# A change to a kernel

A Trainium2 kernel in Tile for eight cores. Each change is traced through the code before it is run; then its result is given, and at the end why.

## The inputs

From the reference program:

~~~python
D_MODEL = 1024
BATCH = 1
SEQ = 512
DEPTH = 1
PLE_DIM = 256
D_FF = 4 * D_MODEL
EPS = 1e-6
RET_HEADS = 4
RET_DK = 128
RET_DV = 256
RET_CHUNK = 128
RET_QK = RET_HEADS * RET_DK
RET_V = RET_HEADS * RET_DV
ATT_PATTERNS = ((128, 1), (512, 4), (2048, 16))
N_GROUPS = len(ATT_PATTERNS)
ATT_HEADS = 4
ATT_HD = 128
ATT_W = ATT_HEADS * ATT_HD
ROPE_THETA = 10000.0
N_BRANCH = 2
IN_SIZES = (RET_QK, RET_QK, RET_V, RET_V,
            N_GROUPS * ATT_W, N_GROUPS * ATT_W, N_GROUPS * ATT_W,
            N_BRANCH * D_MODEL)
D_IN = int(sum(IN_SIZES))
IN_OFFSETS = tuple(int(o) for o in np.cumsum(IN_SIZES)[:-1])
kernel_name = "hybrid_gated_retention_dilated_attn_block"
_drawn_inputs = setup_float32
def setup_float32(seed: int = 0) -> dict:
    key = jax.random.key(0)
    ks = jax.random.split(key, 20)
    f32 = jnp.float32
    def nrm(k, shape, scale):
        return jax.random.normal(k, shape, f32) * scale
    def gain(k, shape):
        return 1.0 + 0.02 * jax.random.normal(k, shape, f32)
    return {
        "x": nrm(ks[0], (BATCH, SEQ, D_MODEL), 1.0),
        "p": nrm(ks[1], (DEPTH, BATCH, SEQ, PLE_DIM), 1.0),
        "w_in": nrm(ks[2], (DEPTH, D_MODEL, D_IN), D_MODEL ** -0.5),
        "b_gate": nrm(ks[3], (DEPTH, N_BRANCH * D_MODEL), 0.01),
        "g_mix": gain(ks[4], (DEPTH, D_MODEL)),
        "q_gain": gain(ks[5], (DEPTH, N_GROUPS, ATT_HD)),
        "k_gain": gain(ks[6], (DEPTH, N_GROUPS, ATT_HD)),
        "ret_gn": gain(ks[7], (DEPTH, RET_V)),
        "w_ret_out": nrm(ks[8], (DEPTH, RET_V, D_MODEL), RET_V ** -0.5),
        "w_att_out": nrm(ks[9], (DEPTH, ATT_W, D_MODEL), ATT_W ** -0.5),
        "w_o": nrm(ks[10], (DEPTH, D_MODEL, D_MODEL), D_MODEL ** -0.5),
        "g_mlp": gain(ks[11], (DEPTH, D_MODEL)),
        "w_up": nrm(ks[12], (DEPTH, D_MODEL, D_FF), D_MODEL ** -0.5),
        "w_down": nrm(ks[13], (DEPTH, D_FF, D_MODEL), D_FF ** -0.5),
        "g_ple": gain(ks[14], (DEPTH, D_MODEL)),
        "w_ple_proj": nrm(ks[15], (DEPTH, PLE_DIM, D_MODEL), PLE_DIM ** -0.5),
        "w_ple_gate": nrm(ks[16], (DEPTH, D_MODEL, D_MODEL), D_MODEL ** -0.5),
    }
def setup_float32(seed=0):
    import zlib
    import numpy as np
    out = dict(_drawn_inputs(seed))
    spreads = {}
    factors = {'b_gate': 28.29,
     'g_mix': 4.202,
     'q_gain': 39.781,
     'k_gain': 39.525,
     'ret_gn': 21.755,
     'g_mlp': 12.223,
     'g_ple': 200.0,
     'p': 8.0,
     'w_ple_proj': 8.0,
     'w_ple_gate': 8.0}
    for name, (base, spread) in spreads.items():
        noise = np.random.default_rng([zlib.crc32(name.encode()), seed]).standard_normal(out[name].shape)
        drawn = base * np.exp(spread * noise) if base else spread * noise
        out[name] = __import__('jax').numpy.asarray(drawn.astype(out[name].dtype))
    for name, factor in factors.items():
        out[name] = (out[name] * factor).astype(out[name].dtype)
    return out
def setup_inputs():
    return {k: jnp.asarray(v).astype(jnp.bfloat16) for k, v in setup_float32(0).items()}
~~~

## The kernel

This version passes the check below. Parts that the changes do not touch are left out, as marked.

~~~python
import numpy as np
import concourse.bass as bass
from concourse import mybir
import concourse.tile as tile
BF = mybir.dt.bfloat16
F32 = mybir.dt.float32
A = mybir.ActivationFunctionType
OP = mybir.AluOpType
G8 = [list(range(8))]
EPS = 1e-6
def input_shard_spec():
    eight = ("core_a", "core_b", "hbm")
    return {
        "w_up": (None, None, eight),
        "w_down": (None, eight, None),
    }
def _slots(par):
    return [par, par + 2, 1 - par, 3 - par]
def _tables():
    import ml_dtypes
    bf = ml_dtypes.bfloat16
    t = np.arange(128)
    att_f = 10000.0 ** (-np.arange(0, 128, 2, dtype=np.float32) / 128)
    ret_f = (1.0 / (10000.0 ** np.linspace(0.0, 1.0, 64, dtype=np.float32))).astype(np.float32)
    rope = np.zeros((2, 128, 2, 4, 128), np.float32)
    masks = np.zeros((2, 128, 6, 128), np.float32)
    rmask = np.zeros((2, 128, 4, 128), np.float32)
    gam = np.zeros((8, 128, 6), np.float32)
    x = t[:, None] - t[None, :]
    for par in range(2):
        sl = _slots(par)
        for s, r in enumerate(sl):
            pos = (4 * t + r).astype(np.float32)
            for i, f in enumerate((att_f, ret_f)):
                ang = (pos[:, None] * f[None, :].astype(np.float32)).astype(np.float64)
                c, sn = np.cos(ang), np.sin(ang)
                rope[par, :, i, s] = np.concatenate([c, sn], 1)
        for i, delta in enumerate((0, -1, 1, 2 * par - 1)):
            d = 4 * x + delta
            masks[par, :, i] = np.where((d >= 0) & (d <= 128), 0, -1e30)
        masks[par, :, 4] = np.where(x >= 0, 0, -1e30)
        masks[par, :, 5] = np.where((x >= 0) & (x % 4 == 0), 0, -1e30)
        for i, delta in enumerate((-1, 0, 2 * par - 1, 0)):
            rmask[par, :, i] = (4 * x + delta >= 0).T
        for h in range(4):
            lg = np.log1p(-np.exp2(-5.0 - h))
            for b in range(2):
                gam[2 * h + par, :, b] = np.exp(lg * (4 * t + sl[b]))
            for s in range(4):
                gam[2 * h + par, :, 2 + s] = np.exp(-lg * (4 * t + sl[s])) * 128 ** -0.5
    perm = np.zeros((64, 64), np.float32)
    for q in range(64):
        par, b, t16 = q // 32, (q // 16) % 2, q % 16
        perm[4 * t16 + 2 * b + par, q] = 1
    return (rope.reshape(2, 128, -1), masks.reshape(2, 128, -1).astype(bf),
            rmask.reshape(2, 128, -1).astype(bf), gam, perm.astype(bf))
def kernel(tc, ins, outs):
    nc = tc.nc
    out = outs[0]
    rope_np, mask_np, rmask_np, gam_np, perm_np = _tables()
    rope_d = nc.inline_tensor(rope_np, name="rope_tab")
    mask_d = nc.inline_tensor(mask_np, name="mask_tab")
    rmask_d = nc.inline_tensor(rmask_np, name="rmask_tab")
    gam_d = nc.inline_tensor(gam_np, name="gam_tab")
    import ml_dtypes
    ident_d = nc.inline_tensor(np.eye(128, dtype=np.float32).astype(ml_dtypes.bfloat16), name="ident_tab")
    perm_d = nc.inline_tensor(perm_np, name="perm_tab")
    pid = nc.sync.partition_id()
    par = nc.sync.snap(pid % 2)
    hd = nc.sync.snap(pid // 2)
    from contextlib import ExitStack
    with ExitStack() as ctx:
        pool = ctx.enter_context(tc.sbuf_pool(name="main", bufs=1))
        wk = ctx.enter_context(tc.sbuf_pool(name="wk", bufs=3))
        psp = ctx.enter_context(tc.psum_pool(name="ps", bufs=1))
        def T(shape, dt, name, tag=None):
            return pool.tile(shape, dt, name=name, tag=tag or name)
        def zps(name="z"):
            return psp.tile([128, 512], F32, name=name, tag="z", bufs=4)
        def tps(name="tp"):
            return psp.tile([128, 8, 128], BF, name=name, tag="t", bufs=2)
        def sps(name="s"):
            return psp.tile([128, 1024], F32, name=name, tag="s", bufs=1)
        ld = nc.sync.dma_start
        x = ins["x"][0]
# ... lines 86 to 100 stand in the diff
        resid = [par, par + 2, 1 - par, 3 - par]
        def ld_x(s):
            ld(out=xs[s], in_=xv[:, bass.ds(resid[s], 1), :].rearrange("t o d -> t (o d)"))
        wQ = T([128, 8, 1024], BF, "wQ", "R2")
        wV = T([128, 8, 384], BF, "wV")
        wRVG = T([128, 8, 512], BF, "wRVG", "R3")
        wG = T([128, 8, 256], BF, "wG")
        def ldw(tile_, j, base, width=128, reg=None):
            reg = hd if reg is None else reg
            ld(out=tile_[:, :, j:j + width], in_=w_in[:, :, bass.ds(reg * width + base, width)])
        AQ, AK, AV, GL = 3072, 4608, 6144, 7680
        rope = T([128, 2, 4, 128], F32, "rope", "R4")
# ... lines 113 to 139 stand in the diff
        ld(out=rm4[:].rearrange("p m c -> p (m c)"), in_=rmask_d[bass.ds(par, 1), :, :].rearrange("o p f -> p (o f)"))
        gnb = T([128, 256], BF, "gnb")
        ld(out=gnb[:], in_=ins["ret_gn"][0:1, bass.ds(hd * 256, 256)].broadcast_to([128, 256]))
# ... lines 143 to 148 stand in the diff
        po = T([64, 256], BF, "po")
        ld(out=xo[:], in_=x[bass.ds(pid * 64, 64), :])
        ld(out=po[:], in_=ins["p"][0, 0][bass.ds(pid * 64, 64), :])
        wro = T([128, 8, 1024], BF, "wro")
        wao = T([128, 4, 1024], BF, "wao")
        wo = T([128, 8, 1024], BF, "wo")
        wup = T([128, 8, 512], BF, "wup")
        wdn = T([128, 4, 1024], BF, "wdn")
        def ldbig(tile_, src, n):
            v = src.rearrange("(k p) n -> p k n", p=128)
            for k in range(0, n, 2):
                ld(out=tile_[:, k:k + 2, :], in_=v[:, k:k + 2, :])
        ldbig(wro, ins["w_ret_out"][0], 8)
        ldbig(wao, ins["w_att_out"][0], 4)
        ldbig(wo, ins["w_o"][0], 8)
        epst = T([128, 1], F32, "epst")
        nc.vector.memset(epst[:], EPS)
        mhalf = T([128, 2], F32, "mhalf")
        nc.vector.memset(mhalf[:], -0.5)
        ones = T([128, 128], BF, "ones")
        nc.vector.memset(ones[:], 1.0)
        onesf = T([128, 128], F32, "onesf")
        nc.vector.memset(onesf[:], 1.0)
        nl128 = T([128, 1], F32, "nl128")
        nc.vector.memset(nl128[:], -float(np.log(128.0)))
        st = T([128, 64], F32, "st")
# ... lines 175 to 181 stand in the diff
        nc.vector.tensor_copy(gm[:], vt[:, 0, 0:8])
        hT = T([128, 8, 512], BF, "hT", "R5")
        lnm = T([128, 4], F32, "lnm")
        lnr = T([128, 4], F32, "lnr")
        rho = T([128, 4], F32, "rho")
        rho2 = T([128, 4], F32, "rho2")
        rhoh = T([128, 4], F32, "rhoh")
        identf = T([128, 128], F32, "identf")
        nc.gpsimd.tensor_copy(identf[:], ident[:])
        def x_in(s):
            tp = tps()
            for k in range(8):
                nc.tensor.transpose(tp[:, k, :], xs[s][:, k * 128:(k + 1) * 128], ident[:])
            nc.vector.tensor_tensor(hT[:, :, s * 128:(s + 1) * 128], tp[:], gm[:].unsqueeze(2).broadcast_to([128, 8, 128]), op=OP.mult)
            junk = wk.tile([128, 1024], BF, name="junk", tag="junk", bufs=1)
            nc.scalar.activation(junk[:], xs[s], A.Square, accum_out=st[:, s:s + 1])
            c = slice(s, s + 1)
            nc.scalar.activation(lnm[:, c], st[:, c], A.Ln, scale=1.0 / 1024, bias=epst[:])
            nc.scalar.activation(rho[:, c], lnm[:, c], A.Exp, scale=-0.5)
            nc.scalar.activation(rho2[:, c], lnm[:, c], A.Exp, scale=-1.0, bias=nl128[:])
            nc.gpsimd.tensor_scalar_mul(lnr[:, c], lnm[:, c], -0.5)
        def mm(z, zc, s, w, c0, n):
            for k in range(8):
                nc.tensor.matmul(z[:, zc:zc + n], hT[:, k, s * 128:(s + 1) * 128], w[:, k, c0:c0 + n],
                                 start=(k == 0), stop=(k == 7))
        ss = T([128, 4, 8], F32, "ss")
        rr = T([128, 4, 8], F32, "rr")
        gain_of = [gains[:, 1, 0, :], gains[:, 0, 0, :], gains[:, 0, 1, :], gains[:, 1, 1, :], gains[:, 0, 2, :], gains[:, 1, 2, :]]
        last_norm = [None]
        u2 = lambda ap: ap.rearrange("p j (u c) -> p j u c", u=2)
        def norm_rope(z, parts, C, S):
            n = len(parts)
            for i, (s, j) in enumerate(parts):
                junk = wk.tile([128, 128], BF, name="junk2", tag="junk", bufs=1)
                nc.scalar.activation(junk[:], z[:, i * 128:(i + 1) * 128], A.Square, accum_out=ss[:, s, j:j + 1])
            i = 0
            while i < n:
                s, j = parts[i]
                e = i
                while e < n and parts[e][0] == s:
                    e += 1
                rc_ = rr[:, s, j:j + e - i]
                nc.scalar.activation(rc_, ss[:, s, j:j + e - i], A.Ln, scale=rho2[:, s:s + 1], bias=epst[:])
                last_norm[0] = nc.scalar.activation(rc_, rc_, A.Exp, scale=-0.5, bias=lnr[:, s:s + 1])
                i = e
            qn = wk.tile([128, 3, 128], F32, name="qn", bufs=2)
            for i, (s, j) in enumerate(parts):
                nc.vector.scalar_tensor_tensor(qn[:, i, :], z[:, i * 128:(i + 1) * 128], rr[:, s, j:j + 1], gain_of[j],
# ... lines 230 to 236 stand in the diff
            qk = wk.tile([128, 3, 128], BF, name="qk")
            nc.gpsimd.tensor_tensor(qk[:, 0:n, 0:64], t1[:, 0:n, 0:64], t2[:, 0:n, 64:128], op=OP.subtract)
            nc.gpsimd.tensor_tensor(qk[:, 0:n, 64:128], t1[:, 0:n, 64:128], t2[:, 0:n, 0:64], op=OP.add)
            return qk
        def tab(i, s, n):
            c = rope[:, i, s, 0:64].unsqueeze(1).unsqueeze(1).broadcast_to([128, n, 2, 64])
            d = rope[:, i, s, 64:128].unsqueeze(1).unsqueeze(1).broadcast_to([128, n, 2, 64])
            return c, d
        def tab23(i):
            c = rope[:, i, 2:4, 0:64].unsqueeze(2).broadcast_to([128, 2, 2, 64])
            d = rope[:, i, 2:4, 64:128].unsqueeze(2).broadcast_to([128, 2, 2, 64])
            return c, d
        def tr(qk, n, *dsts):
            tp = tps()
            for i in range(n):
                nc.tensor.transpose(tp[:, i, :], qk[:, i, :], ident[:])
            for (d, a, b) in dsts:
# ... lines 254 to 288 stand in the diff
        mm(z0, 256, 0, wQ, 640, 128)
        a2 = norm_rope(z0, [(0, 3), (0, 4), (0, 5)], *tab(0, 0, 3))
        mm(z1, 256, 1, wQ, 640, 128)
        a3 = norm_rope(z1, [(1, 3), (1, 4), (1, 5)], *tab(0, 1, 3))
# ... lines 293 to 300 stand in the diff
        z23 = zps()
        z0 = zps()
# ... lines 303 to 320 stand in the diff
        send = T([128, 8, 224], BF, "send")
        def att_scores(b):
            S = sps()
            blocks = [(qkT[:, 1, b, :], (qkT[:, 0, 0, :], qkT[:, 0, 1, :], k0T[:, 0, :], k0T[:, 1, :])[s]) for s in range(4)]
            blocks.append((qkT[:, 2, b, :], qkT[:, 3, b, :]))
            blocks.append((qkT[:, 4, b, :], qkT[:, 5, b, :]))
            for i, (q, k) in enumerate(blocks):
                nc.tensor.matmul(S[:, i * 128:(i + 1) * 128], q, k, start=True, stop=False)
                nc.tensor.matmul(S[:, i * 128:(i + 1) * 128], ident[:], mask[:, MI[b][i], :], start=False, stop=True)
            m = wk.tile([128, 4], F32, name="m")
            nc.vector.tensor_reduce(m[:, 0:1], S[:, 0:768], axis=mybir.AxisListType.X, op=OP.max)
            nc.vector.tensor_scalar_mul(m[:, 1:2], m[:, 0:1], -SC)
            P = wk.tile([128, 768], BF, name="P", bufs=2)
            nc.scalar.activation(P[:], S[:, 0:768], A.Exp, bias=m[:, 1:2], scale=SC, accum_out=m[:, 2:3])
            nc.vector.reciprocal(m[:, 3:4], m[:, 2:3])
            return P, m
        def att_pt(P):
            tp = tps()
            for i in range(6):
                nc.tensor.transpose(tp[:, i, :], P[:, i * 128:(i + 1) * 128], ident[:])
            PT = wk.tile([128, 6, 128], BF, name="PT", bufs=2)
            nc.vector.tensor_copy(PT[:], tp[:, 0:6, :])
            return PT
        def att_pv(b, PT, m):
            o = zps("o")
            vs = [v[:, s, 0, :] for s in range(4)] + [v[:, b, 1, :], v[:, b, 2, :]]
# ... lines 347 to 384 stand in the diff
            nc.scalar.activation(rv[:, s, :], z[:, c0:c0 + 256], A.Copy, scale=rho[:, s:s + 1])
        def silu(z, s):
            e = wk.tile([128, 256], F32, name="e", bufs=2)
            with tc.issue_after(pre1.ins):
# ... lines 389 to 420 stand in the diff
        vt = tps("vt")
        nc.tensor.transpose(vt[:, 0, 0:26], vecs[:], ident[0:26, 0:26])
        vec = T([128, 18], F32, "vec")
        nc.vector.tensor_copy(vec[:], vt[:, 0, 8:26])
        nb = T([128, 2], F32, "nb")
        nc.gpsimd.tensor_scalar_mul(nb[:], vec[:, 16:18], 0.5)
        def gate_mm(g):
            z = zps("zg")
            for k in range(8):
                nc.tensor.matmul(z[:], wG[:, k, g * 128:(g + 1) * 128], hT[:, k, :], start=(k == 0), stop=(k == 7))
            return z
        def gate_out(z, g):
            e = wk.tile([128, 512], F32, name="eg", tag="big", bufs=4)
            nc.vector.tensor_tensor(e[:], z[:], rhob[:], op=OP.mult)
            with tc.issue_after(pre1.ins):
                t = nc.scalar.activation(e[:], e[:], A.Tanh, scale=0.5, bias=nb[:, g:g + 1])
            nc.vector.tensor_scalar(
# ... lines 438 to 463 stand in the diff
        gate_out(zg, 0)
        zg = gate_mm(1)
        for b, y in ((0, y0), (1, y1)):
            nc.vector.scalar_tensor_tensor(yo[:, b, 1:3, :].rearrange("p f c -> p (f c)"), y[:, 0:256], my[:, 2 + b:3 + b],
                                           sg[:, b, :], op0=OP.mult, op1=OP.mult)
# ... lines 469 to 474 stand in the diff
            n = cc.remote_dma_broadcast_einops(rc[:], send[:], remote_sem=sem, rearrange="R p S f -> S p R f")
            cc.wait_inc(sem, n, acquire=[rc[:]])
        wpg = T([128, 8, 1024], BF, "wpg", "R2")
        wpp = T([128, 2, 1024], BF, "wpp")
        def hold(tile_, n, on):
            nc.gpsimd.tensor_copy(tile_[:, :, 0:1], on.unsqueeze(2).broadcast_to([128, n, 1]) if n else on)
        hold(wup, 8, rc[:, 0, 0:1])
        hold(wpp, 2, rc[:, 0, 0:1])
        hold(wdn, 4, rc[:, 0, 0:1])
        ldbig(wup, ins["w_up"][0], 8)
        ldbig(wpp, ins["w_ple_proj"][0], 2)
        ldbig(wdn, ins["w_down"][0], 4)
        xoT = T([128, 8, 64], BF, "xoT")
        tp = tps()
        for k in range(8):
            nc.tensor.transpose(tp[:, k, 0:64], xo[:, k * 128:(k + 1) * 128], perm[:])
        nc.vector.tensor_copy(xoT[:], tp[:, :, 0:64])
        poT = T([128, 2, 64], BF, "poT")
        tp = tps()
        for k in range(2):
            nc.tensor.transpose(tp[:, k, 0:64], po[:, k * 128:(k + 1) * 128], perm[:])
        nc.vector.tensor_copy(poT[:], tp[:, 0:2, 0:64])
        def rhs(h, f):
            return rc[:, 2 * h:2 * h + 2, f * 32:(f + 1) * 32]
        rb = zps("rb")
        ab = zps("ab")
        for ct in range(8):
            cs = slice(ct * 128, (ct + 1) * 128)
            for k in range(8):
                nc.tensor.matmul(rb[:, ct * 64:(ct + 1) * 64], wro[:, k, cs], rhs(k // 2, 1 + k % 2), start=(k == 0), stop=(k == 7))
        for ct in range(8):
            cs = slice(ct * 128, (ct + 1) * 128)
            for k in range(4):
                nc.tensor.matmul(ab[:, ct * 64:(ct + 1) * 64], wao[:, k, cs], rhs(k, 0), start=(k == 0), stop=(k == 3))
        mix = T([128, 8, 64], BF, "mix")
        ta = wk.tile([128, 8, 64], F32, name="ta", tag="big", bufs=4)
        tb = wk.tile([128, 8, 64], F32, name="tb", tag="big", bufs=4)
        def gated(dst, ps, g):
            gv = rc[:, 4 * g:4 * g + 4, 96:224].rearrange("p R (j q) -> p R j q", j=2)
            d4 = dst[:].rearrange("p (R j) q -> p R j q", j=2)
            p4 = ps[:].rearrange("p (R j q) -> p R j q", j=2, q=64)
            nc.vector.tensor_tensor(d4[:, 0::2], p4[:, 0::2], gv[:, 0::2], op=OP.mult)
            for hf in range(2):
                nc.vector.tensor_tensor(d4[:, 1::2, :, hf * 32:hf * 32 + 32], p4[:, 1::2, :, hf * 32:hf * 32 + 32],
                                        gv[:, 1::2, :, (1 - hf) * 32:(1 - hf) * 32 + 32], op=OP.mult)
        gated(ta, rb, 0)
        gated(tb, ab, 1)
        nc.vector.tensor_tensor(mix[:], ta[:], tb[:], op=OP.add)
        wop = zps("wop")
        for ct in range(8):
            for k in range(8):
                nc.tensor.matmul(wop[:, ct * 64:(ct + 1) * 64], wo[:, k, ct * 128:(ct + 1) * 128], mix[:, k, :],
                                 start=(k == 0), stop=(k == 7))
        x1 = T([128, 8, 64], F32, "x1")
        nc.vector.tensor_tensor(x1[:].rearrange("p c t -> p (c t)"), wop[:], xoT[:].rearrange("p c t -> p (c t)"), op=OP.add)
        with tc.issue_after(last_tanh.ins):
            pre2 = nc.scalar.preload_act_table_set("natural_log_exp_and_others")
        def col_norm(src, g0, dst):
            sq = wk.tile([128, 8, 64], BF, name="sq", bufs=1)
            nc.scalar.activation(sq[:], src[:], A.Square)
            sp = zps("ssp")
            for k in range(8):
                nc.tensor.matmul(sp[:, 0:64], ones[:], sq[:, k, :], start=(k == 0), stop=(k == 7))
            r = wk.tile([128, 64], F32, name="r")
            with tc.issue_after(pre2.ins):
                last_norm[0] = rsq(r[:], sp[:, 0:64], 1024)
            xg = wk.tile([128, 8, 64], F32, name="xg", tag="big", bufs=4)
            nc.vector.tensor_tensor(xg[:], src[:], vec[:, g0:g0 + 8].unsqueeze(2).broadcast_to([128, 8, 64]), op=OP.mult)
            nc.vector.tensor_tensor(dst[:], xg[:], r[:].unsqueeze(1).broadcast_to([128, 8, 64]), op=OP.mult)
        x1n = T([128, 8, 64], BF, "x1n")
        col_norm(x1, 0, x1n)
        xg_all = T([128, 8, 8, 64], BF, "xg_all", "R1")
        with tc.collective(replica_groups=G8, shared_outs=[xg_all[:]], sems=1) as cc:
            (sem,) = cc.sems
            n = cc.remote_dma_broadcast_einops(xg_all[:].rearrange("p r c t -> p r (c t)"),
                                               x1n[:].rearrange("p c t -> p (c t)"), remote_sem=sem, repeat="R p f -> S p R f")
            cc.wait_inc(sem, n, acquire=[xg_all[:]])
        hold(wpg, 8, xg_all[:, 0, 0, 0:1])
        ldbig(wpg, ins["w_ple_gate"][0], 8)
        u = T([128, 4, 512], BF, "u")
        for f in range(4):
            z = zps()
            for k in range(8):
                nc.tensor.matmul(z[:], wup[:, k, f * 128:(f + 1) * 128], xg_all[:, :, k, :], start=(k == 0), stop=(k == 7))
            rl = wk.tile([128, 512], F32, name="rl", tag="big", bufs=4)
            nc.scalar.activation(rl[:], z[:], A.Relu)
            nc.vector.tensor_tensor(u[:, f, :], rl[:], z[:], op=OP.mult)
# ... lines 562 to 567 left out
        with tc.collective(replica_groups=G8, shared_outs=[dra[:]], sems=NP) as cc:
            for i in range(NP):
                for c in range(CP):
                    ct = i * CP + c
                    z = zps()
                    for k in range(4):
                        nc.tensor.matmul(z[:], wdn[:, k, ct * 128:(ct + 1) * 128], u[:, k, :], start=(k == 0), stop=(k == 3))
                    (nc.vector.tensor_copy if c % 2 else nc.scalar.copy)(
# ... lines 576 to 580 left out
        pj = zps("pj")
# ... lines 582 to 588 left out
        for i in range(NP):
            z = zps("dsum")
            for r in range(8):
                nc.tensor.matmul(z[:, 0:CP * 64], ident[:], drecv[i][:, r].rearrange("p c t -> p (c t)"),
                                 start=(r == 0), stop=(r == 7))
            cs = slice(i * CP, (i + 1) * CP)
            nc.vector.tensor_tensor(x2[:, cs, :].rearrange("p c t -> p (c t)"), z[:, 0:CP * 64],
                                    x1[:, cs, :].rearrange("p c t -> p (c t)"), op=OP.add)
        x2n = T([128, 8, 64], BF, "x2n")
        col_norm(x2, 8, x2n)
        x2t = wk.tile([128, 512], F32, name="x2t", tag="big", bufs=4)
        for hf in range(2):
            tpf = zps("tpf")
            for c in range(4):
                nc.tensor.transpose(tpf[0:64, c * 128:(c + 1) * 128], x2[:, hf * 4 + c, :], identf[:])
            nc.scalar.copy(x2t[hf * 64:(hf + 1) * 64, :], tpf[0:64, :])
        gp = zps("gp")
# ... lines 606 to 609 left out
        eg = wk.tile([128, 512], F32, name="egp", tag="big", bufs=4)
        with tc.issue_after(last_norm[0].ins):
            nc.scalar.preload_act_table_set("exp_and_others")
            nc.scalar.activation(eg[:], gp[:], A.Tanh, scale=0.5)
        nc.vector.scalar_tensor_tensor(eg[:], eg[:], 1.0, pjs[:], op0=OP.add, op1=OP.mult)
        ob = T([128, 512], BF, "ob")
        nc.vector.tensor_tensor(ob[:], eg[:], x2t[:], op=OP.add)
# ... lines 617 to 630 left out
~~~

## The check

Each version is built for the chip and then run in the instruction-level simulator with its race detector on. The run must end, and the outputs must be finite and agree with the reference within bounds. A version can fail by a data race, a semaphore race, a deadlock, NaN or inf, wrong values, a read of memory that it has not written, or a refusal by the build. The simulator fills memory that was never written with NaN and refuses most reads of bytes that still belong to an earlier tile. Tile gives a tile its slot at its first write; tiles of one tag take their slots in the order in which the code first writes them, while other ready work may be reordered; a deadlock over slots is found when the kernel is built. The race detector takes semaphore waits and drains, with what follows from them, as order. Queue order serves between TensorE's matmuls and transposes, except in the row-tile case below; on another engine it does not order a compute instruction's write after an earlier compute instruction's read, whatever the distance. It also counts as data races, when nothing orders them, two engines on one PSUM bank and 32-partition quadrant, reads included; two matmuls from different row tiles of one tiling mode into one bank and quadrant; and two Pool instructions in which different Q7 cores both read or both write the same 16 partitions, the cores being counted from each operand's start partition. A wait on an engine's compute instruction covers its earlier compute instructions. Most reads of SBUF or PSUM bytes last written under another tensor's name are refused, padding included.

## Change 1, to the kernel above

~~~diff
--- before.py
+++ after.py
@@ -86,15 +86,10 @@
         w_in = ins["w_in"][0].rearrange("(k p) n -> p k n", p=128)
         ident = T([128, 128], BF, "ident")
         nc.scalar.dma_start(out=ident[:], in_=ident_d[:, :])
+        pre0 = nc.scalar.preload_act_table_set("natural_log_exp_and_others")
         vecs = T([26, 128], BF, "vecs")
         nc.scalar.dma_start(out=vecs[0:8, :], in_=ins["g_mix"].rearrange("o (c p) -> (o c) p", p=128))
         gains = T([128, 2, 3, 128], BF, "gains")
-        nc.scalar.dma_start(out=gains[:, 1].rearrange("p g c -> p (g c)"),
-                            in_=ins["k_gain"].rearrange("o g c -> o (g c)").broadcast_to([128, 384]))
-        nc.scalar.dma_start(out=gains[:, 0].rearrange("p g c -> p (g c)"),
-                            in_=ins["q_gain"].rearrange("o g c -> o (g c)").broadcast_to([128, 384]))
-        nc.scalar.dma_start(out=vecs[8:16, :], in_=ins["g_mlp"].rearrange("o (c p) -> (o c) p", p=128))
-        nc.scalar.dma_start(out=vecs[16:24, :], in_=ins["g_ple"].rearrange("o (c p) -> (o c) p", p=128))
         xall = T([128, 4, 1024], BF, "xall", "R1")
         xs = [xall[:, s, :] for s in range(4)]
         xv = x.rearrange("(t r) d -> t r d", r=4)
@@ -113,27 +108,30 @@
         def ld_rope(i):
             ld(out=rope[:, i].rearrange("p s c -> p (s c)"),
                in_=rope_d[bass.ds(par, 1), :, i * 512:(i + 1) * 512].rearrange("o p f -> p (o f)"))
+        gam = T([128, 6], F32, "gam")
+        mask = T([128, 6, 128], BF, "mask")
         ld_x(0)
         ld_x(1)
         ldw(wQ, 0, AK)
         ld_x(2)
         ld_x(3)
+        ldw(wQ, 768, 512)
+        ld_rope(0)
+        for a, nm in ((1, "k_gain"), (0, "q_gain")):
+            ld(out=gains[:, a].rearrange("p g c -> p (g c)"),
+               in_=ins[nm].rearrange("o g c -> o (g c)").broadcast_to([128, 384]))
         ldw(wQ, 128, AQ)
         ldw(wQ, 256, AQ + 512)
-        ld_rope(0)
+        ld_rope(1)
+        ld(out=gam[:], in_=gam_d[bass.ds(pid, 1), :, :].rearrange("o p f -> p (o f)"))
+        ldw(wQ, 896, 0)
         ldw(wQ, 384, AK + 512)
         ldw(wQ, 512, AQ + 1024)
         ldw(wQ, 640, AK + 1024)
         ldw(wV, 0, AV)
+        ld(out=mask[:].rearrange("p m c -> p (m c)"), in_=mask_d[bass.ds(par, 1), :, :].rearrange("o p f -> p (o f)"))
         ldw(wV, 128, AV + 512)
-        mask = T([128, 6, 128], BF, "mask")
-        ld(out=mask[:].rearrange("p m c -> p (m c)"), in_=mask_d[bass.ds(par, 1), :, :].rearrange("o p f -> p (o f)"))
         ldw(wV, 256, AV + 1024)
-        gam = T([128, 6], F32, "gam")
-        ld(out=gam[:], in_=gam_d[bass.ds(pid, 1), :, :].rearrange("o p f -> p (o f)"))
-        ldw(wQ, 768, 512)
-        ld_rope(1)
-        ldw(wQ, 896, 0)
         ldw(wRVG, 0, 1024, 256)
         ldw(wRVG, 256, 2048, 256)
         rm4 = T([128, 4, 128], BF, "rm4")
@@ -143,6 +141,8 @@
         ldw(wG, 0, GL, 256, pid)
         bg = ins["b_gate"].rearrange("o (c p) -> (o c) p", p=128)
         ld(out=vecs[24:26, :], in_=bg[bass.ds(pid * 2, 2), :])
+        ld(out=vecs[8:16, :], in_=ins["g_mlp"].rearrange("o (c p) -> (o c) p", p=128))
+        ld(out=vecs[16:24, :], in_=ins["g_ple"].rearrange("o (c p) -> (o c) p", p=128))
         perm = T([64, 64], BF, "perm")
         ld(out=perm[:], in_=perm_d[:, :])
         xo = T([64, 1024], BF, "xo")
@@ -175,7 +175,14 @@
         def rsq(dst, src, n):
             nc.scalar.activation(dst, src, A.Ln, scale=1.0 / n, bias=epst[:])
             return nc.scalar.activation(dst, dst, A.Exp, scale=-0.5)
-        nc.scalar.preload_act_table_set("natural_log_exp_and_others")
+        fill = T([128, 512], BF, "fill")
+        nc.vector.memset(fill[:], 0.0)
+        def warm(n, after=None):
+            w = sps("warm")
+            with (tc.issue_after(after.ins) if after is not None else ExitStack()):
+                for i in range(n):
+                    nc.tensor.matmul(w[:, 0:512], fill[:, 0:128], fill[:], start=True, stop=True)
+        warm(8)
         vt = tps("vt")
         nc.tensor.transpose(vt[:, 0, 0:8], vecs[0:8, :], ident[0:8, 0:8])
         gm = T([128, 8], F32, "gm")
@@ -230,7 +237,7 @@
                                                op0=OP.mult, op1=OP.mult)
             t1 = wk.tile([128, 3, 128], F32, name="t1", bufs=2)
             t2 = wk.tile([128, 3, 128], F32, name="t2", bufs=2)
-            nc.gpsimd.tensor_tensor(u2(t1[:, 0:n, :]), u2(qn[:, 0:n, :]), C, op=OP.mult)
+            nc.vector.tensor_tensor(u2(t1[:, 0:n, :]), u2(qn[:, 0:n, :]), C, op=OP.mult)
             nc.vector.tensor_tensor(u2(t2[:, 0:n, :]), u2(qn[:, 0:n, :]), S, op=OP.mult)
             return rot(t1, t2, n)
         def rot(t1, t2, n):
@@ -254,35 +261,61 @@
                 nc.scalar.copy(d, tp[:, a:b, :] if b - a > 1 else tp[:, a, :])
         qkT = T([128, 6, 2, 128], BF, "qkT")
         k0T = T([128, 2, 128], BF, "k0T")
+        gamr = T([128, 6], F32, "gamr")
+        nc.gpsimd.tensor_tensor(gamr[:, 0:2], gam[:, 0:2], rho[:, 0:2], op=OP.mult)
+        nc.gpsimd.tensor_tensor(gamr[:, 2:6], gam[:, 2:6], rho[:], op=OP.mult)
+        rqT = T([128, 2, 128], BF, "rqT")
+        rkT = T([128, 4, 128], BF, "rkT")
+        def ret_rope(z, parts):
+            n = len(parts)
+            t1 = wk.tile([128, 3, 128], F32, name="t1", bufs=2)
+            t2 = wk.tile([128, 3, 128], F32, name="t2", bufs=2)
+            for i, (s, g) in enumerate(parts):
+                zz = z[:, i * 128:(i + 1) * 128].rearrange("p (u c) -> p u c", u=2)
+                c = rope[:, 1, s, 0:64].unsqueeze(1).broadcast_to([128, 2, 64])
+                d = rope[:, 1, s, 64:128].unsqueeze(1).broadcast_to([128, 2, 64])
+                w2 = lambda ap: ap.rearrange("p (u c) -> p u c", u=2)
+                nc.vector.scalar_tensor_tensor(w2(t1[:, i, :]), zz, gamr[:, g:g + 1], c, op0=OP.mult, op1=OP.mult)
+                nc.vector.scalar_tensor_tensor(w2(t2[:, i, :]), zz, gamr[:, g:g + 1], d, op0=OP.mult, op1=OP.mult)
+            return rot(t1, t2, n)
         x_in(0)
         x_in(1)
         z0 = zps()
+        z1 = zps()
+        z23 = sps("z23")
         mm(z0, 0, 0, wQ, 0, 128)
         x_in(2)
-        z1 = zps()
         mm(z1, 0, 1, wQ, 0, 128)
         x_in(3)
         nc.gpsimd.tensor_scalar_mul(rhoh[:], rho[:], 0.5)
-        z23 = zps()
+        nc.gpsimd.tensor_tensor(gamr[:, 0:2], gam[:, 0:2], rho[:, 0:2], op=OP.mult)
+        nc.gpsimd.tensor_tensor(gamr[:, 2:6], gam[:, 2:6], rho[:], op=OP.mult)
         mm(z23, 0, 2, wQ, 0, 128)
         mm(z23, 128, 3, wQ, 0, 128)
-        k23 = norm_rope(z23, [(2, 0), (3, 0)], *tab23(0))
+        k23 = norm_rope(z23[:, 0:512], [(2, 0), (3, 0)], *tab23(0))
+        mm(z23, 512, 2, wQ, 768, 128)
+        mm(z23, 640, 3, wQ, 768, 128)
+        r23 = ret_rope(z23[:, 512:1024], [(2, 4), (3, 5)])
+        zr0 = zps()
+        zr1 = zps()
+        mm(zr0, 0, 0, wQ, 768, 128)
+        mm(zr1, 0, 1, wQ, 768, 128)
         mm(z0, 128, 0, wQ, 128, 128)
         mm(z1, 128, 1, wQ, 128, 128)
         mm(z0, 256, 0, wQ, 256, 128)
         a0 = norm_rope(z0, [(0, 0), (0, 1), (0, 2)], *tab(0, 0, 3))
         mm(z1, 256, 1, wQ, 256, 128)
         a1 = norm_rope(z1, [(1, 0), (1, 1), (1, 2)], *tab(0, 1, 3))
-        rps = zps("rps")
-        for s in range(4):
-            dg = wk.tile([128, 128], F32, name="dg", bufs=2)
-            nc.gpsimd.tensor_scalar_mul(dg[:], identf[:], rho[:, s:s + 1])
-            nc.tensor.matmul(rps[:, s * 128:(s + 1) * 128], onesf[:], dg[:], start=True, stop=True)
+        mm(zr0, 128, 0, wQ, 896, 128)
+        r0 = ret_rope(zr0, [(0, 2), (0, 0)])
+        mm(zr1, 128, 1, wQ, 896, 128)
+        r1 = ret_rope(zr1, [(1, 3), (1, 1)])
+        tr(k23, 2, (k0T[:], 0, 2))
         z0 = zps()
         z1 = zps()
         mm(z0, 0, 0, wQ, 384, 128)
         mm(z1, 0, 1, wQ, 384, 128)
-        tr(k23, 2, (k0T[:], 0, 2))
+        tr(r23, 2, (rkT[:, 2:4, :], 0, 2))
         mm(z0, 128, 0, wQ, 512, 128)
         mm(z1, 128, 1, wQ, 512, 128)
         tr(a0, 3, (qkT[:, 0:3, 0, :], 0, 3))
@@ -293,8 +326,6 @@
         with tc.issue_after(last_norm[0].ins):
             pre1 = nc.scalar.preload_act_table_set("exp_and_others")
         tr(a1, 3, (qkT[:, 0:3, 1, :], 0, 3))
-        rhob = T([128, 512], F32, "rhob")
-        nc.scalar.copy(rhob[:], rps[:])
         v = T([128, 4, 3, 128], BF, "v")
         def v_out(z, c0, s, n):
             nc.scalar.activation(v[:, s, 0:n, :].rearrange("p g c -> p (g c)"), z[:, c0:c0 + n * 128], A.Copy, scale=rho[:, s:s + 1])
@@ -303,18 +334,28 @@
         z1 = zps()
         mm(z23, 0, 2, wV, 0, 128)
         mm(z23, 128, 3, wV, 0, 128)
+        v_out(z23, 0, 2, 1)
+        v_out(z23, 128, 3, 1)
+        tr(r0, 2, (rkT[:, 0, :], 0, 1), (rqT[:, 0, :], 1, 2))
         mm(z0, 0, 0, wV, 0, 128)
         mm(z1, 0, 1, wV, 0, 128)
-        v_out(z23, 0, 2, 1)
-        v_out(z23, 128, 3, 1)
-        tr(a2, 3, (qkT[:, 3:6, 0, :], 0, 3))
+        tr(r1, 2, (rkT[:, 1, :], 0, 1), (rqT[:, 1, :], 1, 2))
         mm(z0, 128, 0, wV, 128, 128)
         mm(z1, 128, 1, wV, 128, 128)
-        tr(a3, 3, (qkT[:, 3:6, 1, :], 0, 3))
+        RS = sps("rs")
+        RST = T([128, 4, 256], BF, "RST")
+        rqf = rqT[:].rearrange("p b t -> p (b t)")
+        rmk = [rm4[:, 1:2, :].broadcast_to([128, 2, 128]), rm4[:, 0:2, :], rm4[:, 2:4, :], rm4[:, 0:3:2, :]]
+        for s in range(4):
+            nc.tensor.matmul(RS[:, s * 256:(s + 1) * 256], rkT[:, s, :], rqf, start=True, stop=True)
+            nc.vector.tensor_tensor(RST[:, s, :].rearrange("p (b q) -> p b q", b=2),
+                                    RS[:, s * 256:(s + 1) * 256].rearrange("p (b q) -> p b q", b=2), rmk[s], op=OP.mult)
         mm(z0, 256, 0, wV, 256, 128)
         v_out(z0, 0, 0, 3)
+        tr(a2, 3, (qkT[:, 3:6, 0, :], 0, 3))
         mm(z1, 256, 1, wV, 256, 128)
         v_out(z1, 0, 1, 3)
+        tr(a3, 3, (qkT[:, 3:6, 1, :], 0, 3))
         MI = ((0, 1, 3, 1, 4, 5), (2, 0, 2, 3, 4, 5))
         yo = T([128, 2, 3, 128], BF, "yo")
         SC = 128 ** -0.5
@@ -347,38 +388,7 @@
             for i in range(6):
                 nc.tensor.matmul(o[:, 0:128], PT[:, i, :], vs[i], start=(i == 0), stop=(i == 5))
             nc.scalar.activation(yo[:, b, 0, :], o[:, 0:128], A.Copy, scale=m[:, 3:4])
-        gamr = T([128, 6], F32, "gamr")
-        nc.gpsimd.tensor_tensor(gamr[:, 0:2], gam[:, 0:2], rho[:, 0:2], op=OP.mult)
-        nc.gpsimd.tensor_tensor(gamr[:, 2:6], gam[:, 2:6], rho[:], op=OP.mult)
-        rqT = T([128, 2, 128], BF, "rqT")
-        rkT = T([128, 4, 128], BF, "rkT")
-        def ret_rope(z, parts):
-            n = len(parts)
-            t1 = wk.tile([128, 3, 128], F32, name="t1", bufs=2)
-            t2 = wk.tile([128, 3, 128], F32, name="t2", bufs=2)
-            for i, (s, g) in enumerate(parts):
-                zz = z[:, i * 128:(i + 1) * 128].rearrange("p (u c) -> p u c", u=2)
-                c = rope[:, 1, s, 0:64].unsqueeze(1).broadcast_to([128, 2, 64])
-                d = rope[:, 1, s, 64:128].unsqueeze(1).broadcast_to([128, 2, 64])
-                w2 = lambda ap: ap.rearrange("p (u c) -> p u c", u=2)
-                nc.vector.scalar_tensor_tensor(w2(t1[:, i, :]), zz, gamr[:, g:g + 1], c, op0=OP.mult, op1=OP.mult)
-                nc.vector.scalar_tensor_tensor(w2(t2[:, i, :]), zz, gamr[:, g:g + 1], d, op0=OP.mult, op1=OP.mult)
-            return rot(t1, t2, n)
-        z23 = zps()
-        z0 = zps()
-        z1 = zps()
-        mm(z23, 0, 2, wQ, 768, 128)
-        mm(z23, 128, 3, wQ, 768, 128)
         P0, m0 = att_scores(0)
-        r23 = ret_rope(z23, [(2, 4), (3, 5)])
-        mm(z0, 0, 0, wQ, 768, 128)
-        mm(z1, 0, 1, wQ, 768, 128)
-        mm(z0, 128, 0, wQ, 896, 128)
-        r0 = ret_rope(z0, [(0, 2), (0, 0)])
-        mm(z1, 128, 1, wQ, 896, 128)
-        r1 = ret_rope(z1, [(1, 3), (1, 1)])
-        PT0 = att_pt(P0)
-        P1, m1 = att_scores(1)
         rv = T([128, 4, 256], BF, "rv")
         sg = T([128, 2, 256], F32, "sg")
         def rv_out(z, c0, s):
@@ -389,32 +399,43 @@
                 nc.scalar.activation(e[:], z[:, 256:512], A.Tanh, scale=rhoh[:, s:s + 1])
             nc.vector.scalar_tensor_tensor(e[:], e[:], 1.0, z[:, 256:512], op0=OP.add, op1=OP.mult)
             nc.gpsimd.tensor_tensor(sg[:, s, :], e[:], gnb[:], op=OP.mult)
+        my = T([128, 4], F32, "my")
+        def ret_y(b):
+            y = zps("y")
+            for s in range(4):
+                nc.tensor.matmul(y[:, 0:256], RST[:, s, b * 128:(b + 1) * 128], rv[:, s, :], start=(s == 0), stop=(s == 3))
+            junk = wk.tile([128, 256], BF, name="junk3", tag="junk", bufs=1)
+            nc.scalar.activation(junk[:], y[:, 0:256], A.Square, accum_out=my[:, b:b + 1])
+            return y
         z23 = zps()
         mm(z23, 0, 2, wRVG, 0, 256)
         rv_out(z23, 0, 2)
-        tr(r23, 2, (rkT[:, 2:4, :], 0, 2))
         mm(z23, 256, 3, wRVG, 0, 256)
         rv_out(z23, 256, 3)
-        tr(r0, 2, (rkT[:, 0, :], 0, 1), (rqT[:, 0, :], 1, 2))
-        att_pv(0, PT0, m0)
+        PT0 = att_pt(P0)
+        P1, m1 = att_scores(1)
         z0 = zps()
         z1 = zps()
         mm(z0, 0, 0, wRVG, 0, 256)
         rv_out(z0, 0, 0)
-        tr(r1, 2, (rkT[:, 1, :], 0, 1), (rqT[:, 1, :], 1, 2))
         mm(z1, 0, 1, wRVG, 0, 256)
         rv_out(z1, 0, 1)
+        att_pv(0, PT0, m0)
+        rhob = T([128, 512], F32, "rhob")
+        rps = zps("rps")
+        for s in range(4):
+            dg = wk.tile([128, 128], F32, name="dg", bufs=2)
+            nc.gpsimd.tensor_scalar_mul(dg[:], identf[:], rho[:, s:s + 1])
+            nc.tensor.matmul(rps[:, s * 128:(s + 1) * 128], onesf[:], dg[:], start=True, stop=True)
+        nc.scalar.copy(rhob[:], rps[:])
         PT1 = att_pt(P1)
+        y0 = ret_y(0)
+        y1 = ret_y(1)
+        nc.gpsimd.tensor_scalar(my[:, 2:4], my[:, 0:2], 1.0 / 256, EPS, op0=OP.mult, op1=OP.add)
+        nc.gpsimd.tensor_tensor(my[:, 2:4], my[:, 2:4], mhalf[:], op=OP.pow)
+        nc.gpsimd.tensor_tensor(my[:, 2:4], my[:, 2:4], rhoh[:, 0:2], op=OP.mult)
         mm(z0, 256, 0, wRVG, 256, 256)
         silu(z0, 0)
-        RS = sps("rs")
-        RST = T([128, 4, 256], BF, "RST")
-        rqf = rqT[:].rearrange("p b t -> p (b t)")
-        rmk = [rm4[:, 1:2, :].broadcast_to([128, 2, 128]), rm4[:, 0:2, :], rm4[:, 2:4, :], rm4[:, 0:3:2, :]]
-        for s in range(4):
-            nc.tensor.matmul(RS[:, s * 256:(s + 1) * 256], rkT[:, s, :], rqf, start=True, stop=True)
-            nc.vector.tensor_tensor(RST[:, s, :].rearrange("p (b q) -> p b q", b=2),
-                                    RS[:, s * 256:(s + 1) * 256].rearrange("p (b q) -> p b q", b=2), rmk[s], op=OP.mult)
         mm(z1, 256, 1, wRVG, 256, 256)
         silu(z1, 1)
         att_pv(1, PT1, m1)
@@ -438,26 +459,14 @@
                 send[:, :, 96 + 64 * g:160 + 64 * g].rearrange("p S (s t) -> p s S t", t=16),
                 e[:].rearrange("p (s S t) -> p s S t", s=4, t=16), 0.5, 0.5, op0=OP.mult, op1=OP.add)
             return t
+        last_tr = [None]
         def pack(b, f0, f1):
             tp = tps()
             for f in range(f0, f1):
-                nc.tensor.transpose(tp[:, f, :], yo[:, b, f, :], ident[:])
+                last_tr[0] = nc.tensor.transpose(tp[:, f, :], yo[:, b, f, :], ident[:])
             nc.vector.tensor_copy(
                 send[:, :, f0 * 32:f1 * 32].rearrange("p S (f b t) -> p b f S t", b=2, t=16)[:, b],
                 tp[:, f0:f1, :].rearrange("p f (S t) -> p f S t", t=16))
-        my = T([128, 4], F32, "my")
-        def ret_y(b):
-            y = zps("y")
-            for s in range(4):
-                nc.tensor.matmul(y[:, 0:256], RST[:, s, b * 128:(b + 1) * 128], rv[:, s, :], start=(s == 0), stop=(s == 3))
-            junk = wk.tile([128, 256], BF, name="junk3", tag="junk", bufs=1)
-            nc.scalar.activation(junk[:], y[:, 0:256], A.Square, accum_out=my[:, b:b + 1])
-            return y
-        y0 = ret_y(0)
-        y1 = ret_y(1)
-        nc.gpsimd.tensor_scalar(my[:, 2:4], my[:, 0:2], 1.0 / 256, EPS, op0=OP.mult, op1=OP.add)
-        nc.gpsimd.tensor_tensor(my[:, 2:4], my[:, 2:4], mhalf[:], op=OP.pow)
-        nc.gpsimd.tensor_tensor(my[:, 2:4], my[:, 2:4], rhoh[:, 0:2], op=OP.mult)
         zg = gate_mm(0)
         pack(0, 0, 1)
         pack(1, 0, 1)
@@ -469,6 +478,7 @@
         pack(0, 1, 3)
         pack(1, 1, 3)
         last_tanh = gate_out(zg, 1)
+        warm(11, last_tr[0])
         rc = T([128, 8, 224], BF, "rc")
         with tc.collective(replica_groups=G8, shared_outs=[rc[:]], sems=1) as cc:
             (sem,) = cc.sems
~~~

### Trace

1. Hunks in order.
- 86: adds `pre0` table preload on ScalarE; drops four ScalarE DMAs (two `gains` halves, `vecs[8:16]`, `vecs[16:24]`).
- 113: reorders the SP loads; creates `gam` and `mask` earlier; adds the `gains` loads.
- 143: adds the `vecs[8:24]` loads on SP.
- 175: removes the old preload; adds `fill` (128x512 BF), `warm` (tag "s") and `warm(8)`.
- 230: the `t1` product moves from Pool to VectorE.
- 254: moves `gamr`, `rqT`, `rkT`, `ret_rope` up, with two `gamr` products; `z23` becomes an `sps` tile; adds `zr0`, `zr1`; a second pair of `gamr` products follows `x_in(3)`; `rps` leaves.
- 293, 303: `rhob` leaves; `RS`/`RST` move up; `tr(a2)`, `tr(a3)` move later.
- 347, 389: old `gamr`/`ret_rope` block leaves; `ret_y`, `my` and `rps`/`rhob` arrive before `silu`.
- 438, 469: `last_tr` added; `warm(11, last_tr[0])` added.

2. Loads. `vecs` rows: 0:8 by ScalarE, 24:26, 8:16 and 16:24 by SP. The first reader is `vecs[0:8, :]`; the reader of all 26 rows, `vecs[:]`, comes far later, after every load. `gains` halves 1 and 0 are both written before `norm_rope`. `mask` and `gam` are still written once each, ahead of their readers. `wQ` columns 0..1023 are all still loaded: 0, 128, 256, 384, 512, 640, 768, 896. Nothing is lost here.

3. `warm`. `fill` is memset to 0 before the matmuls read it. Stationary is `fill[:, 0:128]`, moving has 512 columns, output `w[:, 0:512]` is one 2 KiB bank; the Trainium skill puts the limit at one bank per matmul, and this fits. `w` is never read, so its slot frees after the matmuls. The tag-"s" chain is warm, z23, rs, s, s, warm with one slot. Does any later one hold the slot while waiting on a following one? Each is read by VectorE or ScalarE work that does not depend on a later "s" tile: `z23` by `norm_rope` and `ret_rope`, `RS` by the `RST` products, `S` by the max and Exp. No cycle there.

4. `z23 = sps("z23")` is 1024 fp32, two banks. `mm(z23, 0, ...)` and `mm(z23, 128, ...)` use bank one; `mm(z23, 512, ...)` and `mm(z23, 640, ...)` use bank two. Each group of eight matmuls closes before the next group in its bank opens, so a later `start` clears bits of finished groups only. `z23[:, 0:512]` and `z23[:, 512:1024]` select the right columns for parts i = 0, 1.

5. Tag "z", four slots. Early: z0, z1, zr0, zr1 fill all four. The next `z0`, `z1` wait for the reads by a0, a1, r0, r1, whose inputs do not depend on the new tiles. Later order: z23, z0, z1, o, rps, y0, y1. z0 and z1 stay until `silu`. z23 frees after `rv_out`, then o after `yo`, so rps takes a free slot; y0 and y1 take those of o and rps. `silu(z0, 0)` then frees one for the second `o`, and `silu(z1, 1)` another for `zg`. y0 and y1 stay until the `yo[:, b, 1:3, :]` products, needing only `sg`, `my` and `yo`. Between them two slots serve o, zg and the second zg, since `gate_out(zg, 0)` reads the first. No slot deadlock appears.

6. The moved rotary product on VectorE reads `qn` and `C`, both in SBUF starting at partition 0, and writes `t1`; legal.

7. Moved `gamr`. The new order is:
`nc.gpsimd.tensor_tensor(gamr[:, 0:2], gam[:, 0:2], rho[:, 0:2], op=OP.mult)`
`nc.gpsimd.tensor_tensor(gamr[:, 2:6], gam[:, 2:6], rho[:], op=OP.mult)`
then the definitions, then `x_in(0)`. Who writes `rho` before these? `rho = T([128, 4], F32, "rho")` only declares it. Its one printed writer is `nc.scalar.activation(rho[:, c], lnm[:, c], A.Exp, scale=-0.5)` inside `x_in(s)`. That is a function body; its first call is `x_in(0)`, after both products.

8. Could a hidden line write `rho` in between? From the `rho` declaration to these products the code is visible in the kernel text or the diff: `x_in`, `mm`, `norm_rope`, `rot`, `tab`, `tr` are definitions. The few lines around 230 and 254 appear in the diff as context. None calls `x_in`. So `rho[:, 0:2]` and `rho[:]` are read with no write before them in program order, and dependency tracking has no producer to wait for; the later writes merely come after these reads.

9. Does the second pair after `x_in(3)` rescue it? It rewrites `gamr[:, 0:2]` and `gamr[:, 2:6]` from complete `rho` before any `ret_rope` reads `gamr`. So the output values would be right. The first pair, however, still executes and reads four columns of `rho` that no instruction has written. The check fails a version for that read whether or not its result is used.

10. Remaining places. `RST` uses `rm4`, loaded on SP, and `rkT`/`rqT`, filled by the four `tr` calls just above it. `rv` rows 0..3 are written before `ret_y`. `rhoh` is written before `my` uses it. `rhob` is written before `gate_out`. `warm(11, last_tr[0])` has `last_tr` set by `pack`. No further fault stands out.

11. Weighing. The premature read of `rho` is certain on every schedule, since no earlier write exists. It could show as NaN in `gamr`, but that NaN is a consequence of the unwritten read and is overwritten; the read itself is met first. The forecast is a failure by reading memory never written.

Verdict before the run: it reads memory that it has not written, or goes out of bounds (chance of passing: 4 in 100).

### Result

The version read memory that it had not written, or went out of bounds.

~~~text
concourse.bass_interp.WorkerFailure: Worker process crashed during simulation: 1 (exit code 1), 2 (exit code 1), 3 (exit code 1), 4 (exit code 1), 5 (exit code 1), 6 (exit code 1), 7 (exit code 1), 8 (exit code 1)
Worker 1 raised RuntimeError: Attempt to read data for sbuf tensor rho_200 (id: 38) accessed memory that's uninitialized
(The other workers' errors are in this exception's `raised`, and on stderr.)
~~~

## Trying a fix

Steps 7 and 8 found this fault. The message's `rho_200` is the tile `rho`; workers 1 to 8 all crashed, and worker 1's printed error names that tile. The two `gamr` products that change 1 put before `x_in(0)` read it. The pair after `x_in(3)` already supplies `gamr`, so the early pair only has to go.

~~~diff
--- before.py
+++ after.py
@@ -263,6 +263,4 @@
         k0T = T([128, 2, 128], BF, "k0T")
         gamr = T([128, 6], F32, "gamr")
-        nc.gpsimd.tensor_tensor(gamr[:, 0:2], gam[:, 0:2], rho[:, 0:2], op=OP.mult)
-        nc.gpsimd.tensor_tensor(gamr[:, 2:6], gam[:, 2:6], rho[:], op=OP.mult)
         rqT = T([128, 2, 128], BF, "rqT")
         rkT = T([128, 4, 128], BF, "rkT")
~~~

With the early pair gone, the first read of `rho` follows all four `x_in` calls, and `gamr` is complete before the first `ret_rope`. No tile, slot or count changes. The remaining risk is a second fault that the early stop hid, in the moved `RS` and `ret_y` blocks. The slot orders of steps 3 and 5 recount without a cycle, so a pass is likely. Chance of passing: 85 in 100.

The patched version passed the check.

The run confirms that `gamr` is complete without the early pair, and that in the simulator no second fault stood behind the crash; the patched version was not run on a chip. The patch cures the fault: the premature read is gone and no order is added. It gives up no overlap and no part of the change's aim, as the deleted products were rewritten before use. The one run tested the other hunks together, so none is proven alone.

## Why change 1 failed

The deciding rule is the check's own: a `tensor_tensor` read of memory that nothing has written fails, whether or not its result is used. With no earlier writer in program order, there is no producer for the read to wait for.

Before the change, the only `gamr` pair stood below all four `x_in` calls, so the operand was complete when it was read.

By the code only the checker objects: on a chip the early pair would multiply stale bytes into `gamr`, and the later pair overwrites all six columns before the first use. Not run.

The trace in hindsight. The forecast was right, and steps 7 to 9 decided it: no `x_in` call precedes the two products, and the second pair saves the values but not the read.

Step 10 is false where it says "the four `tr` calls just above it". Three `tr` calls fill `rkT`/`rqT`: for `r23`, `r0` and `r1`, and the `r23` one stands further up, before the `wV` products.

The patched version keeps the slot reuse of steps 3 and 5 and the bank use of step 4; the doubt over slots was closed when the kernel was built, and that over the banks closes in the simulator. The NaN in `gamr` that step 11 allows for was not met.

To carry over. When a block of setup products is moved up past the calls that fill its operands, check that no copy is left where an operand is only declared; a later copy that rewrites the result does not excuse the early read under this check.
